# A change to a kernel

A Trainium2 kernel in raw Bass. Each change is traced through the code before it is run; then its result is given, and at the end why.

## The inputs

From the reference program:

~~~python
D_MODEL = 1024
BATCH = 1
SEQ = 256
DEPTH = 2
DEC_BATCH = 1
DEC_SEQ = 64
PAST_LEN = 512
CHUNK = 64
POOL_WINDOWS = (2, 4, 8, 16)
N_POOL_GROUPS = len(POOL_WINDOWS)
POOL_GW = D_MODEL // N_POOL_GROUPS
POOL_BUF = max(POOL_WINDOWS) - 1
WINDOW = 128
N_BACK = WINDOW // CHUNK
HEAD_DIM = 64
N_HEADS = D_MODEL // HEAD_DIM
N_KV_HEADS = 4
GROUP = N_HEADS // N_KV_HEADS
D_FF = 7 * D_MODEL // 2
N_EXPERTS = 8
TOP_K = 2
PLE_DIM = 256
EPS = 1e-6
N_A = DEPTH // 2
N_B = DEPTH - N_A
N_DENSE = (DEPTH + 1) // 2
N_MOE = DEPTH // 2
NEG = -1e30
kernel_name = 'yoco_pool_swa_sink_stream_step'
_drawn_inputs = setup_inputs
def setup_inputs(seed: int = 0) -> dict:
    key = jax.random.key(seed)
    ks = iter(jax.random.split(key, 40))
    f32 = jnp.float32
    def nrm(shape, scale=1.0):
        return jax.random.normal(next(ks), shape, f32) * scale
    kv_buf = _kv_buf_len()
    kvw = N_KV_HEADS * HEAD_DIM
    qw = N_HEADS * HEAD_DIM
    return {
        'x_prompt': nrm((BATCH, SEQ, D_MODEL)),
        'x_sample': nrm((DEC_BATCH, DEC_SEQ, D_MODEL)),
        'state_pool': nrm((N_A, DEC_BATCH, POOL_BUF, D_MODEL)),
        'cache_k': nrm((DEC_BATCH, kv_buf, N_KV_HEADS, HEAD_DIM)),
        'cache_v': nrm((DEC_BATCH, kv_buf, N_KV_HEADS, HEAD_DIM)),
        'p_prompt': nrm((DEPTH, BATCH, SEQ, PLE_DIM)),
        'p_sample': nrm((DEPTH, DEC_BATCH, DEC_SEQ, PLE_DIM)),
        'g_mix': 1.0 + nrm((DEPTH, D_MODEL), 0.05),
        'g_ffn': 1.0 + nrm((DEPTH, D_MODEL), 0.05),
        'g_ple': 1.0 + nrm((DEPTH, D_MODEL), 0.05),
        'g_kv': 1.0 + nrm((D_MODEL,), 0.05),
        'g_final': 1.0 + nrm((D_MODEL,), 0.05),
        'w_pool': nrm((N_A, N_POOL_GROUPS, POOL_GW, POOL_GW), POOL_GW ** -0.5),
        'pool_scale': 1.0 + nrm((N_A, D_MODEL), 0.1),
        'w_q': nrm((N_B, D_MODEL, qw), D_MODEL ** -0.5),
        'b_q': nrm((N_B, qw), 0.02),
        'w_k': nrm((D_MODEL, kvw), D_MODEL ** -0.5),
        'b_k': nrm((kvw,), 0.02),
        'w_v': nrm((D_MODEL, kvw), D_MODEL ** -0.5),
        'b_v': nrm((kvw,), 0.02),
        'w_o': nrm((N_B, qw, D_MODEL), qw ** -0.5),
        'sinks': nrm((N_B, N_HEADS), 0.5),
        'w1_dense': nrm((N_DENSE, D_MODEL, D_FF), D_MODEL ** -0.5),
        'w3_dense': nrm((N_DENSE, D_MODEL, D_FF), D_MODEL ** -0.5),
        'w2_dense': nrm((N_DENSE, D_FF, D_MODEL), D_FF ** -0.5),
        'w_router': nrm((N_MOE, D_MODEL, N_EXPERTS), D_MODEL ** -0.5),
        'b_router': nrm((N_MOE, N_EXPERTS), 0.01),
        'w1_moe': nrm((N_MOE, N_EXPERTS, D_MODEL, D_FF), D_MODEL ** -0.5),
        'w3_moe': nrm((N_MOE, N_EXPERTS, D_MODEL, D_FF), D_MODEL ** -0.5),
        'w2_moe': nrm((N_MOE, N_EXPERTS, D_FF, D_MODEL), D_FF ** -0.5),
        'w_ple_proj': nrm((DEPTH, PLE_DIM, D_MODEL), PLE_DIM ** -0.5),
        'w_ple_gate': nrm((DEPTH, D_MODEL, D_MODEL), D_MODEL ** -0.5),
    }
def setup_inputs(seed=0):
    import zlib
    import numpy as np
    out = dict(_drawn_inputs(seed))
    spreads = {}
    factors = {'g_ple': 2.957, 'b_q': 8.0, 'b_k': 3.053, 'sinks': 34.518, 'b_router': 4.858, 'b_v': 2.674}
    for name, (base, spread) in spreads.items():
        noise = np.random.default_rng([zlib.crc32(name.encode()), seed]).standard_normal(out[name].shape)
        drawn = base * np.exp(spread * noise) if base else spread * noise
        out[name] = __import__('jax').numpy.asarray(drawn.astype(out[name].dtype))
    for name, factor in factors.items():
        out[name] = (out[name] * factor).astype(out[name].dtype)
    return out
~~~

## The kernel

This version passes the check below. Parts that the changes do not touch are left out, as marked.

~~~python
import concourse.bass as bass
from concourse import mybir
from contextlib import ExitStack
F32 = mybir.dt.float32
F32R = mybir.dt.float32r
BF16 = mybir.dt.bfloat16
I32 = mybir.dt.int32
U32 = mybir.dt.uint32
ALU = mybir.AluOpType
ACT = mybir.ActivationFunctionType
AX = mybir.AxisListType
P = 128
D, TP, TS = 1024, 256, 64
T = TP + TS
KC = D // P
FF = 3584
FC = FF // P
NE = 8
# ... lines 19 to 24 left out
G_MIX0, G_FFN0, G_PLE0, G_KV, G_MIX1, G_FFN1, G_PLE1, G_FIN, POOL_SC, B_Q, B_K, B_V = range(12)
NVEC = 12
# ... lines 27 to 35 left out
Q_O = Q_Q + 4
Q_EMB = Q_O + 4
# ... lines 38 to 55 left out
def build(nc, A):
    ctx = ExitStack()
    with ctx:
        def sb(name, shape, dt=F32):
            return ctx.enter_context(nc.sbuf_tensor("s_" + name, shape, dt))
        def sem(name):
            return ctx.enter_context(nc.semaphore(name))
        PS = ctx.enter_context(nc.psum_tensor("PS", [P, 8, 512], F32))
# ... lines 64 to 67 left out
        G = sb("G", [P, FC * T])
        xT = sb("xT", [P, KC, T])
        hT = sb("hT", [P, KC, T])
        sq = sb("sq", [P, KC * T])
        pT = sb("pT", [P, 2 * T])
        vec = sb("vec", [P, NVEC, KC])
# ... lines 74 to 76 left out
        eps = sb("eps", [P, 1])
        ones = sb("ones", [P, P])
# ... lines 79 to 83 left out
        wr = sb("wr", [P, KC, NE])
        br = sb("br", [P, NE])
        lgT = sb("lgT", [NE, T])
        stdc, rsc = sb("stdc", [P, 3]), sb("rsc", [P, 3])
# ... lines 88 to 109 left out
        y_dram = nc.dram_tensor("y_dram", (T + P, D), F32, kind="Internal").ap()
        rows_dram = nc.dram_tensor("rows_dram", (T, D), F32, kind="Internal").ap()
# ... lines 112 to 119 left out
        xrows, hrows = view(G, 0, 3 * D, 3), view(G, 3 * D, 3 * D, 3)
        gB = view(G, 6 * D, D)
        steady, first = view(G, 7 * D, 4 * BAND, 4), view(G, 7 * D + 4 * BAND, 4 * BAND, 4)
        tail, head = view(G, 7 * D + 8 * BAND, 4 * TS, 4), view(G, 7 * D + 8 * BAND + 4 * TS, 16)
# ... lines 124 to 131 left out
        xw, yrows = view(G, 4 * T, KC * T, KC), view(G, 12 * T, 3 * D, 3)
        def squared(k):
            return sq3 if k < 5 else hT
        NKEY = TP + 128 + TS
# ... lines 136 to 143 left out
        hrow = view(G, pb0, 3 * D, 3)
        xrow = view(G, FC * T - D, D)
        yrow = view(G, pb0 - 640, D)
        yback = view(G, FC * T - 4 * D, 3 * D, 3)
# ... lines 148 to 151 left out
        x_loaded = [sem("x_loaded0"), sem("x_loaded1")]
        rows_loaded = [sem(f"rows_loaded{t}") for t in range(3)]
        g_loaded, ssq_ready, std3_ready, hrows_ready = sem("g_loaded"), sem("ssq_ready"), sem("std3_ready"), sem("hrows_ready")
        built, inv_ready, head_ready, bands, band_done = sem("built"), sem("inv_ready"), sem("head_ready"), sem("bands"), sem("band_done")
        vec_loaded, small_loaded, hist_loaded, p_loaded, cache_loaded = (sem(n) for n in (
            "vec_loaded", "small_loaded", "hist_loaded", "p_loaded", "cache_loaded"))
        raw_loaded = [sem(f"raw_loaded{s}") for s in range(NRAW)]
        pool_stored, kv_stored, y_stored = sem("pool_stored"), sem("kv_stored"), sem("y_stored")
        hi_ready, lo_ready, unit_done = sem("hi_ready"), sem("lo_ready"), sem("unit_done")
        slots_freed = sem("slots_freed")
# ... lines 162 to 167 stand in the diff
        silu_done, gu_ready, gh_ready, gl_ready = sem("silu_done"), sem("gu_ready"), sem("gh_ready"), sem("gl_ready")
        eple_ready, sig_ready = sem("eple_ready"), sem("sig_ready")
        k_ready, vT_ready, vt_done, v_ready, q_ready = (sem(n) for n in ("k_ready", "vT_ready", "vt_done", "v_ready", "q_ready"))
        masked, crossed = sem("masked"), sem("crossed")
        score_done, max_ready, exp_done, p_ready = sem("score_done"), sem("max_ready"), sem("exp_done"), sem("p_ready")
        pT_done, pT_ready, pv_done, oh_ready, ol_ready = sem("pT_done"), sem("pT_ready"), sem("pv_done"), sem("oh_ready"), sem("ol_ready")
        lgT_done, lgT_ready = sem("lgT_done"), sem("lgT_ready")
        lg_done, top_ready, gexp_ready, sel_ready, pos_done, routed = (sem(n) for n in (
            "lg_done", "top_ready", "gexp_ready", "sel_ready", "pos_done", "routed"))
        hrow_done, hrow_ready = sem("hrow_done"), sem("hrow_ready")
        ixs_ready, ixn_ready, empty_ready = sem("ixs_ready"), sem("ixn_ready"), sem("empty_ready")
        rows_stored, xrow_loaded, ix_ready, sn_ready, fetch_begun = sem("rows_stored"), sem("xrow_loaded"), sem("ix_ready"), sem("sn_ready"), sem("fetch_begun")
        msilu_done, gum_ready, t_done, th_ready, tl_ready = (sem(n) for n in ("msilu_done", "gum_ready", "t_done", "th_ready", "tl_ready"))
        P_ready, gath_done, xh_ready, xl_ready, slots_done, gs_ready = (sem(n) for n in (
            "P_ready", "gath_done", "xh_ready", "xl_ready", "slots_done", "gs_ready"))
        y_ready, y_summed, y_back, yT_done, y_added, stepped = (sem(n) for n in (
            "y_ready", "y_summed", "y_back", "yT_done", "y_added", "stepped"))
        number_ready, number_done, number_taken = sem("number_ready"), sem("number_done"), sem("number_taken")
        rs_ready, yfirst_ready, ysecond_ready = sem("rs_ready"), sem("yfirst_ready"), sem("ysecond_ready")
        PT_ready, yh_ready, yl_ready, scat_done, gate_ready, gpart_ready = (sem(n) for n in (
# ... lines 188 to 190 left out
        def _(sp):
# ... lines 192 to 203 left out
            for t in range(3):
                r = TS if t == 2 else P
# ... lines 206 to 210 left out
            sp.dma_start(vec[:, :, :], A["vec"]).then_inc(vec_loaded, 16)
            trunk(Q_UP + 1)
            for c in (0, 4):
                sp.dma_start(xT[:, c:c + 4, :], A["xT"][:, c * T:c * T + 4 * T].rearrange("p (k t) -> p k t", k=4)).then_inc(x_loaded[c // 4], 16)
# ... lines 215 to 218 left out
            sp.dma_start(wr[:, :, :], A["w_router"].rearrange("(k p) n -> p k n", p=P)).then_inc(small_loaded, 16)
# ... lines 220 to 244 left out
            for half in range(2):
                for t in range(3):
                    r = TS if t == 2 else P
                    o = 512 * half
                    sp.wait_ge(hrow_ready, 3 * half + t + 1)
# ... lines 250 to 278 left out
        def _(pool):
            pool.memset(ones[:, :], 1.0).then_inc(consts, 1)
            pool.memset(eps[:, :], EPS).then_inc(consts, 1)
            pool.iota(iota_i[:, :], pattern=[[1, 16]], base=1, channel_multiplier=0).then_inc(consts, 1)
            pool.dma_start(hrows[TS:TS + HIST, 2, :], A["hist"]).then_inc(hist_loaded, 16)
# ... lines 284 to 319 left out
            pool.memset(valid[TS:P, 2, :], 0.0).then_inc(consts, 1)
# ... lines 321 to 324 left out
            pool.dma_start(A["pool_sample"], hrows[TS - HIST:TS, 2, :]).then_inc(pool_stored, 16)
# ... lines 326 to 358 left out
        def _(act):
            act.sem_inc(sq_ready, KC)
            act.sem_inc(std_ready, 1)
            act.sem_inc(silu_done, 2)
            act.sem_inc(y_ready, 2)
            def hi(q, r=0):
# ... lines 365 to 367 left out
                for o in (0, UNIT // 2):
                    nc.scalar.activation(Sh[:, q % NSPL, o:o + UNIT // 2], raw[:, q % NRAW, o:o + UNIT // 2], ACT.Copy).then_inc(hi_ready, 1)
            tables = [0]
            def table(f):
                tables[0] += 1
                nc.scalar.activation(spare[:, tables[0]:tables[0] + 1], eps[:, :], f)
            def squares(k, c0, c1):
                for c in range(c0, c1):
                    act.wait_ge(x_ready, KC * (k - 1) + c + 1)
                    nc.scalar.activation(squared(k)[:, c, :], xT[:, c, :], ACT.Square).then_inc(sq_ready, 1)
            def root(k):
                act.wait_ge(stat_done, k + 1)
                nc.scalar.activation(std[:, :], PS[:, STATB[k], 0:T], ACT.Sqrt, bias=eps[:, :], scale=1.0 / D).then_inc(std_ready, 1)
            def root_columns(k):
                act.wait_ge(stat_done, k + 1)
                nc.scalar.activation(stdc[:, 0:2], PS[:, STATB[k], 0:2], ACT.Sqrt, bias=eps[:, :], scale=1.0 / D)
                nc.scalar.activation(stdc[0:TS, 2:3], PS[0:TS, STATB[k], 2:3], ACT.Sqrt, bias=eps[0:TS, :], scale=1.0 / D).then_inc(std_ready, 1)
            def weighted(g, k, c0, c1):
                out = hT if k == 4 else xw
                for c in range(c0, c1):
                    act.wait_ge(x_ready, KC * (k - 1) + c + 1)
                    nc.scalar.activation(out[:, c, :], xT[:, c, :], ACT.Copy, scale=vec[:, g, c:c + 1]).then_inc(h_ready, 1)
            def high_g(s, g, k, c0=0, c1=KC):
                for c in range(c0, c1):
                    act.wait_ge(x_ready, KC * (k - 1) + (c | (k == 1)) + 1)
                    nc.scalar.activation(operand(Ah, s, c), xT[:, c, :], ACT.Copy, scale=vec[:, g, c:c + 1]).then_inc(hh_ready, 1)
            act.wait_ge(consts, 2)
            table(ACT.Sqrt)
            for t in range(3):
                r = TS if t == 2 else P
                act.wait_ge(rows_loaded[t], 16)
                nc.scalar.activation(sq[0:r, D * (t % 2):D * (t % 2) + D], xrows[0:r, t, :], ACT.Square, accum_out=ssq[0:r, t:t + 1]).then_inc(ssq_ready, 1)
                act.wait_ge(ssq_ready, t + 1)
                nc.scalar.activation(std3[0:r, t:t + 1], ssq[0:r, t:t + 1], ACT.Sqrt, bias=eps[0:r, :], scale=1.0 / D).then_inc(std3_ready, 1)
            hi(0)
            for c in range(KC):
                act.wait_ge(band_done, c + 1)
                nc.scalar.activation(Ah3[:, c, :], PS[:, c, 0:T], ACT.Copy).then_inc(hh_ready, 1)
# ... lines 406 to 409 left out
            squares(1, 0, KC)
# ... lines 411 to 416 left out
            def high_gu(d, src):
                o = GUOFF[d]
                nc.scalar.activation(view(Ah, o, 2 * T), src, ACT.Copy).then_inc(gh_ready, 1)
# ... lines 420 to 445 left out
            table(ACT.Sqrt)
            act.wait_ge(p_loaded, 16)
            nc.scalar.activation(view(Ah, PA[0], 2 * T), pT[:, :], ACT.Copy).then_inc(ph_ready, 1)
            def embedding(layer, q, n):
                if n < KC - 1:
                    act.wait_ge(part_done, 7 * (15 + layer) + n + 1)
                else:
                    act.wait_ge(unit_done, q + 1)
                c = ORDS[layer][n]
                nc.scalar.activation(ep3s[layer][:, c, :], PS[:, EBANK[n] if layer else c, 0:T], ACT.Copy).then_inc(eple_ready, 1)
            def gate_phase(layer, k, s, g, q, r, ahead):
                for c in range(KC):
                    high_g(s, g, k, c, c + 1)
                    if not layer:
                        embedding(0, q, c)
                if ahead:
                    hi(q + 2, r)
                squares(k, 0, KC)
                table(ACT.Sqrt)
                if ahead:
                    hi(q + 3, r)
# ... lines 467 to 487 stand in the diff
                        act.wait_ge(hrow_done, 7 + t)
                        nc.scalar.activation(yrows[0:r, t, 0:512], PS[0:r, t, :], ACT.Copy, scale=rsc[0:r, t:t + 1]).then_inc(yfirst_ready, 1)
            gate_phase(0, 2, 2, G_PLE0, Q_PROJ, 0, True)
            act.wait_ge(unit_done, Q_PROJ + 5)
            high_g(3, G_KV, 3, 3, KC)
            squares(3, 0, KC)
            table(ACT.Sqrt)
# ... lines 495 to 506 left out
            for a in range(2):
                nc.scalar.activation(kTt[:, a, 0:TP], hT[:, a, 0:TP], ACT.Identity, bias=vec[:, B_K, a:a + 1])
                nc.scalar.activation(kTt[:, a, TP + 128:NKEY], hT[:, a, TP:T], ACT.Identity,
                                     bias=vec[:, B_K, a:a + 1]).then_inc(k_ready, 1)
            act.wait_ge(kvs_ready, 2)
            for a in range(2):
                nc.scalar.activation(vT[:, a, :], hT[:, 2 + a, :], ACT.Identity, bias=vec[:, B_V, a:a + 1]).then_inc(vT_ready, 1)
            hi(Q_V + 3)
            act.wait_ge(p_loaded, 32)
            nc.scalar.activation(view(Ah, PA[1], 2 * T), pT[:, :], ACT.Copy).then_inc(ph_ready, 1)
            def query(u):
                act.wait_ge(qs_ready, u + 1)
                for c in (2 * u, 2 * u + 1):
                    nc.scalar.activation(qT[:, c, :], hT[:, 4 + 2 * (u % 2) + c % 2, :], ACT.Identity, bias=vec[:, B_Q, c:c + 1]).then_inc(q_ready, 1)
                if u < 3:
                    hi(Q_Q + u + 3)
            def exps(j):
# ... lines 524 to 528 left out
                for h in range(2):
                    nc.scalar.activation(pp[:, b0 + h, 0:256], PS[:, b0 + h, 0:256], ACT.Exp, scale=0.125,
                                         bias=neg[:, h:h + 1], accum_out=acc[:, h:h + 1])
                    nc.scalar.activation(pp[:, b0 + h, 256:384], PS[:, b0 + h, 256:384], ACT.Exp, scale=0.125,
                                         bias=neg[:, 2 + h:3 + h], accum_out=acc[:, 2 + h:3 + h])
                nc.scalar.activation(psm[:, j % 2, 0:192].rearrange("p (b n) -> p b n", b=2), PS[:, b0:b0 + 2, 384:480], ACT.Exp,
                                     scale=0.125, bias=neg[:, 4:5], accum_out=acc[:, 4:5])
                nc.scalar.activation(st[:, o + 20:o + 25], st[:, o + 10:o + 15], ACT.Exp).then_inc(exp_done, 1)
            def high_o(j):
                act.wait_ge(pv_done, j + 1)
                nc.scalar.activation(Ah3[:, j, :], PS[:, PVBANK[j % 2], 0:T], ACT.Copy).then_inc(oh_ready, 1)
            table(ACT.Exp)
# ... lines 541 to 546 left out
            for j in range(KC):
                if 1 <= j < KC - 1:
                    exps(j + 1)
                for n in range(2):
                    act.wait_ge(pT_done, 2 * j + n + 1)
                    nc.scalar.activation(pTr[:, 2 * (j % 2) + n, :], PS[:, 5 + n, :], ACT.Copy).then_inc(pT_ready, 1)
                if j:
                    high_o(j - 1)
            high_o(KC - 1)
            hi(Q_O + 2)
            table(ACT.Sqrt)
            hi(Q_O + 3)
            for u in range(4):
                for c in (2 * u, 2 * u + 1):
                    squares(4, c, c + 1)
# ... lines 562 to 578 stand in the diff
            embedding(1, Q_EMB, 1)
            table(ACT.Silu)
            def high_x(hf, count):
                act.wait_ge(gath_done, count)
                nc.scalar.activation(view(Ah, 512 * hf, 512), PS[:, 1 + 3 * hf, :], ACT.Copy).then_inc(xh_ready, 1)
            hi(Q_O + 6)
            for n in range(2, KC):
                embedding(1, Q_EMB, n)
# ... lines 587 to 591 left out
            def turn(at, last):
                def high_t(b):
                    act.wait_ge(t_done, at(NBK) + (b + 1))
                    nc.scalar.activation(view(Ah, 1024 + 512 * (b % 2), 512), PS[:, 0, :], ACT.Copy).then_inc(th_ready, 1)
                for n in range(NU):
# ... lines 597 to 607 left out
                    if n == NU - 1:
# ... lines 609 to 612 left out
                        for hf in range(2):
                            if last:
                                nc.scalar.activation(view(ysh, 512 * hf, 512), PS[:, 6 + hf, :], ACT.Copy, scale=gs[:, 0:1]).then_inc(yh_ready, 1)
                            else:
                                nc.scalar.activation(yrow[:, 512 * hf:512 * hf + 512], PS[:, 6 + hf, :], ACT.Copy,
                                                     scale=gs[:, 0:1]).then_inc(y_ready, 1)
# ... lines 619 to 625 left out
        def _(pe):
            def mm(out, w, m, start, stop, **kw):
                return nc.tensor.matmul(out, w, m, start=start, stop=stop, **kw)
            def mm3(out, wh, wl, xh, xl, start, stop, **kw):
                mm(out, wh, xh, start, False, **kw)
                mm(out, wh, xl, False, False, **kw)
                return mm(out, wl, xh, False, stop, **kw)
# ... lines 633 to 641 left out
            def norm(k):
                pe.wait_ge(sum_ready, k)
                mm(PS[:, STATB[k], 0:T], ones[:, :], squared(k)[:, 0, :], True, True).then_inc(stat_done, 1)
            def norm_columns(k):
                pe.wait_ge(sum_ready, k)
                for t in range(3):
                    r = TS if t == 2 else P
                    last = mm(PS[0:r, STATB[k], t:t + 1], squared(k)[:, 0, P * t:P * t + r], ones[:, 0:1], True, True)
                last.then_inc(stat_done, 1)
            def banded(t, c):
                g, r = c // 2, TS + HIST if t == 2 else P
                o, n, w = ((0, BAND, first), (P, P, steady), (TP, TS, tail))[t]
                return mm(PS[:, c, o:o + n], hrows[0:r, t, P * c:P * c + P], w[0:r, g, 0:n], t == 0, t == 2, skip_group_check=True)
            pe.sem_inc(stat_done, 1)
# ... lines 656 to 680 left out
            def up_unit(j, r=0):
# ... lines 682 to 684 left out
                if own:
                    if j % 2:
                        pe.wait_ge(std_ready, 2)
# ... lines 688 to 705 left out
            def first_units():
# ... lines 707 to 712 left out
                pe.wait_ge(x_ready, 2)
# ... lines 714 to 717 left out
                pe.wait_ge(x_ready, 4)
# ... lines 719 to 751 left out
            def embed(layer, q, ns):
                wh, wl = unit(q, 2)
                pe.wait_ge(pl_ready, layer + 1)
                pAh, pAl = (view(x, PA[layer], 2 * T, 2) for x in (Ah, Al))
                for n in ns:
                    c = ORDS[layer][n]
                    bank = EBANK[n] if layer else c
                    if not layer:
                        pe.wait_ge(x_ready, KC + n + 1)
                    elif n < 6:
                        pe.wait_ge(hrow_ready, n + 1)
                    elif n == 7:
                        pe.wait_ge(eple_ready, KC + 2)
                    for i in range(2):
                        last = mm3(PS[:, bank, 0:T], wh[:, i, P * c:P * c + P], wl[:, i, P * c:P * c + P], pAh[:, i, :], pAl[:, i, :], i == 0, i == 1)
                    last.then_inc(unit_done if n == KC - 1 else part_done, 1)
            def gate_phase(layer, k, s, q, r):
                order = ORDS[layer]
                if not layer:
                    embed(layer, q, range(KC))
                for u in range(4):
                    wh, wl = unit(q + 1 + u, KC, r)
                    for f in range(2):
                        c = 2 * u + f
                        if c == 3:
                            pe.wait_ge(eple_ready, KC * layer + order.index(7) + 1)
                            norm(k)
                        if c == 7:
                            pe.wait_ge(std_ready, k + 1)
                        pe.wait_ge(eple_ready, KC * layer + order.index(c) + 1)
                        dense(PS[:, c, 0:T], wh, wl, f, Ah3, Al3, (hl_ready, KC * s)).then_inc(unit_done if f else half_done, 1)
                if layer:
                    def turned(t, c, bank):
                        r = TS if t == 2 else P
                        return nc.tensor.transpose(PS[0:r, bank, P * (c % 4):P * (c % 4) + P], xw[:, c, P * t:P * t + r], ident[:, :])
                    pe.wait_ge(h_ready, KC + 4)
                    for t in range(3):
# ... lines 789 to 802 stand in the diff
            chunk_by_chunk(Q_K, (0, 2), 3, kv_left)
            pe.wait_ge(gsc_ready, KC)
            norm(3)
            def scores(j):
                a, b0 = j // 4, 2 * (j % 2)
                def part(b, half, c0, cols, q0, keys):
                    o = 64 * b
                    return mm(PS[64 * half:64 * half + 64, b0 + b, c0:c0 + cols], qT[o:o + 64, j, q0:q0 + 64],
                              kTt[o:o + 64, a, keys:keys + cols], True, True, skip_group_check=True)
                def sample(b, half):
                    o = 64 * b
                    return mm(PS[o:o + 64, b0 + half, 384:480], qT[o:o + 64, j, TP:T],
                              kTt[o:o + 64, a, TP + 96 * half:TP + 96 * half + 96], True, True, skip_group_check=True)
# ... lines 816 to 829 left out
            for u in range(4):
# ... lines 831 to 837 left out
                if u == 1:
                    pe.wait_ge(std_ready, 4)
# ... lines 840 to 844 left out
                if u == 1:
                    pe.wait_ge(vT_ready, 2)
                    for t in range(3):
                        n = TS if t == 2 else P
# ... lines 849 to 863 left out
            def outputs(j):
# ... lines 865 to 868 left out
                for step in range(5):
                    for b in range(2):
                        o, h, bank = 64 * b, 2 * (j % 2) + b, PVBANK[j % 2]
                        vc = slice(64 * (2 * a + b), 64 * (2 * a + b) + 64)
                        if step < 2:
                            mm(PS[o:o + 64, bank, P:2 * P], vv[:, step, vc], pTr[:, h, P * step:P * step + P], step == 0, step == 1, skip_group_check=True)
                        elif step == 2:
                            mm(PS[o:o + 64, bank, 0:P], vv[:, 0, vc], pTr[:, h, 2 * P:3 * P], True, True, skip_group_check=True)
                        elif step == 3:
                            mm(PS[o:o + 64, bank, TP:T], vv[:, 3, vc], pTr[:, 2 * (j % 2), 384 + o:384 + o + 64], True, False, skip_group_check=True)
                        else:
                            last = mm(PS[o:o + 64, bank, TP:T], vv[0:64, 2, vc], pTr[0:64, 2 * (j % 2) + 1, 384 + o:384 + o + 64], False, True, skip_group_check=True)
                last.then_inc(pv_done, 1)
            for j in range(KC):
                if j < KC - 2:
                    pe.wait_ge(q_ready, j + 3)
                    pe.wait_ge(exp_done, j + 1)
                    scores(j + 2)
                transposed(j)
# ... lines 888 to 895 stand in the diff
                    last.then_inc(hrow_done, 1)
            for u in range(4):
                wh, wl = unit(Q_O + u, KC)
                if u >= 2:
                    pe.wait_ge(x_ready, 3 * KC + 2 * u - 2)
                for f in range(2):
                    dense(PS[:, 2 * (u % 2) + f, 0:T], wh, wl, f, Ah3, Al3, (ol_ready, 0)).then_inc(unit_done if f else half_done, 1)
            pe.wait_ge(h_ready, 4)
# ... lines 904 to 927 stand in the diff
                    for c in range(4):
                        last = nc.tensor.transpose(PS[:, 1 + 3 * hf, P * c:P * c + P], xrow[:, 512 * hf + P * c:512 * hf + P * c + P], ident[:, :])
                    last.then_inc(gath_done, 1)
            def slot_info():
# ... lines 932 to 943 stand in the diff
            pe.wait_ge(sn_ready, 1)
            gather(1)
            pe.wait_ge(eple_ready, KC + 8)
            pe.wait_ge(routed, 1)
            m = pe.value_load(extra[0:1, 0:1], min_val=0, max_val=2)
            def turn(at, last):
                def up(kind, b, h):
# ... lines 951 to 981 left out
                def earlier(c):
# ... lines 983 to 986 left out
                    for t in range(3):
                        r = TS if t == 2 else P
# ... lines 989 to 1013 left out
            for c in range(KC):
# ... lines 1015 to 1017 left out
                mm(PS[:, c, 0:T], ysh[:, o], PT[:, :], True, False)
                mm(PS[:, c, 0:T], ysl[:, o], PT[:, :], False, True).then_inc(scat_done, 1)
            gate_phase(1, 5, 5, Q_MOE + NU - 1, end)
        @block.vector
        def _(v):
# ... lines 1023 to 1027 left out
            def lo(q, r=0):
                for half in range(2):
                    v.wait_ge(hi_ready, r * (2 * NRAW) + (2 * q + half + 1))
                    o = half * (UNIT // 2)
# ... lines 1032 to 1036 left out
            def norm(k):
                v.wait_ge(std_ready, k + 1)
                link(nc.vector.reciprocal(rstd[:, :], std[:, :]))
            def low_g(s, g, c):
                v.wait_ge(hh_ready, KC * s + c + 1)
                nc.vector.scalar_tensor_tensor(out=operand(Al, s, c), in0=xT[:, c, :], scalar=vec[:, g, c:c + 1], in1=operand(Ah, s, c).bitcast(F32),
                                               op0=ALU.mult, op1=ALU.subtract).then_inc(hl_ready, 1)
            def tree(k):
                v.wait_ge(sq_ready, KC * k + KC)
                q3 = squared(k)
# ... lines 1047 to 1056 stand in the diff
            v.sem_inc(gu_ready, 2)
            v.sem_inc(tl_ready, 1)
            v.sem_inc(gum_ready, 1)
            v.wait_ge(consts, 3)
            link(nc.vector.tensor_copy(st[:, 0:16], iota_i[:, :]))
            nc.vector.reciprocal(inv[:, :], st[:, 0:16]).then_inc(inv_ready, 1)
            v.wait_ge(head_ready, 1)
            link(nc.vector.tensor_tensor(head, head, ident[:, 0:16], ALU.subtract))
            def band(g, w):
# ... lines 1066 to 1068 left out
                nc.vector.tensor_copy(tail[0:TS, g, :], steady[0:TS, g, 0:TS])
                nc.vector.tensor_copy(tail[TS:TS + HIST, g, :], steady[TS:TS + HIST, g, BAND - TS:BAND]).then_inc(bands, 1)
            def normed(t):
                r = TS if t == 2 else P
# ... lines 1073 to 1075 left out
                nc.vector.scalar_tensor_tensor(out=hrows[0:r, t, :], in0=xrows[0:r, t, :], scalar=rs[0:r, t:t + 1], in1=gB[0:r, :],
                                               op0=ALU.mult, op1=ALU.mult).then_inc(hrows_ready, 1)
# ... lines 1078 to 1090 left out
            for c in range(KC):
# ... lines 1092 to 1101 left out
                nc.vector.scalar_tensor_tensor(out=xT[:, c, :], in0=PS[:, c, 0:T], scalar=vec[:, POOL_SC, c:c + 1],
                                               in1=xT[:, c, :], op0=ALU.mult, op1=ALU.add).then_inc(x_ready, 1)
# ... lines 1104 to 1110 left out
            def glu_dense(r, b, out):
                bank = 6 if isinstance(r, int) and r == 0 and b == 1 else 2
                v.wait_ge(silu_done, r * 6 + (2 * b + 4))
                nc.vector.tensor_tensor(sg, sg, rstd2, ALU.mult).then_inc(sgr_ready, 1)
                v.wait_ge(sgr_ready, r * 3 + (b + 1))
                v.wait_ge(unit_done, r * 6 + (Q_UP + 2 * b + 2))
                nc.vector.tensor_tensor(out, sg, PS[:, bank:bank + 2, 0:T], ALU.mult).then_inc(gu_ready, 2)
            def gate_scaled(r, b):
# ... lines 1119 to 1121 left out
                nc.vector.tensor_tensor(gmt, PS[:, bank:bank + 2, 0:T], rstd2, ALU.mult).then_inc(gm_ready, 1)
# ... lines 1123 to 1156 left out
            for c in range(KC):
# ... lines 1158 to 1161 left out
                nc.vector.tensor_tensor(xT[:, c, :], xT[:, c, :], PS[:, (c + 4) % 8, 0:T], ALU.add).then_inc(x_ready, 1)
                if c:
                    low_g(2, G_PLE0, c - 1)
            low_g(2, G_PLE0, KC - 1)
            def gate_phase(layer, k, s, g, q, r, ahead):
                if ahead:
                    lo(q + 2, r)
                tree(k)
                if ahead:
# ... lines 1171 to 1176 stand in the diff
                        else:
                            v.wait_ge(half_done, 12 * layer + c // 2 + 1)
                        nc.vector.tensor_tensor(sig[:, c % 2, :], PS[:, c, 0:T], rstd[:, :], ALU.mult).then_inc(gsc_ready, 1)
                    if c:
                        d = c - 1
                        v.wait_ge(eple_ready, KC * layer + ORDS[layer].index(d) + 1)
                        v.wait_ge(sig_ready, KC * layer + d + 1)
                        link(nc.vector.tensor_tensor(gtm[:, d % 2, :], sig[:, d % 2, :], ep3s[layer][:, d, :], ALU.mult))
                        nc.vector.tensor_tensor(xT[:, d, :], xT[:, d, :], gtm[:, d % 2, :], ALU.add).then_inc(x_ready, 1)
                    if c == 2:
                        lo(q + 4, r)
                    if ahead and c in (4, 6):
# ... lines 1189 to 1195 stand in the diff
                low_g(3, G_KV, c)
            tree(3)
            lo(Q_GATE + 6)
            for c in range(KC):
                low_g(4, G_MIX1, c)
            norm(3)
            for a in range(2):
                nc.vector.tensor_tensor(hT[:, 2 * a:2 * a + 2, :], PS[:, 2 * a:2 * a + 2, 0:T], rstd2, ALU.mult).then_inc(kvs_ready, 1)
# ... lines 1204 to 1207 left out
            def query_scaled(u):
# ... lines 1209 to 1211 left out
                nc.vector.tensor_tensor(hT[:, 4 + 2 * (u % 2):6 + 2 * (u % 2), :], PS[:, QBANK[u]:QBANK[u] + 2, 0:T], rstd2,
                                        ALU.mult).then_inc(qs_ready, 1)
# ... lines 1214 to 1220 left out
            nc.vector.tensor_copy(vv[0:TS, 2, :], PS[0:TS, 1, 0:256]).then_inc(v_ready, 1)
# ... lines 1222 to 1232 left out
            def maxima(j):
# ... lines 1234 to 1239 left out
                link(nc.vector.scalar_tensor_tensor(out=mx, in0=mx, scalar=0.125, in1=sinks[:, 5 * j:5 * j + 5], op0=ALU.mult, op1=ALU.max))
                nc.vector.tensor_scalar(neg, mx, -1.0, None, ALU.mult)
                nc.vector.tensor_tensor(ds_, sinks[:, 5 * j:5 * j + 5], mx, ALU.subtract).then_inc(max_ready, 1)
            def probabilities(j):
# ... lines 1244 to 1248 left out
                nc.vector.tensor_scalar(psm[:, j % 2, 0:192], psm[:, j % 2, 0:192], acc[:, 4:5], None, ALU.mult)
                for h in range(2):
                    nc.vector.tensor_scalar(pp[:, b0 + h, 0:256], pp[:, b0 + h, 0:256], acc[:, h:h + 1], None, ALU.mult)
                    nc.vector.tensor_scalar(pp[:, b0 + h, 256:384], pp[:, b0 + h, 256:384], acc[:, 2 + h:3 + h], None, ALU.mult).then_inc(p_ready, 1)
# ... lines 1253 to 1268 left out
            for u in range(4):
                for c in (2 * u, 2 * u + 1):
# ... lines 1271 to 1274 left out
                    nc.vector.tensor_tensor(xT[:, c, :], xT[:, c, :], PS[:, c % 4, 0:T], ALU.add).then_inc(x_ready, 1)
                    if c >= 2:
                        added(4, c - 1)
# ... lines 1278 to 1280 left out
            v.wait_ge(std_ready, 5)
# ... lines 1282 to 1305 left out
            nc.vector.tensor_tensor(sel[:, :, :], eq[:, :, :], valid[:, :, :], ALU.mult).then_inc(sel_ready, 1)
# ... lines 1307 to 1327 left out
            def place_slots(count):
                nc.vector.scalar_tensor_tensor(out=empty[:, :], in0=sn[:, 0:1], scalar=0.0, in1=slot[:, :],
                                               op0=ALU.is_ge, op1=ALU.mult).then_inc(empty_ready, 1)
# ... lines 1331 to 1342 left out
            link(nc.vector.tensor_tensor(rt[:, :, 1], rt[:, :, 1], rt[:, :, 0], ALU.mult))
            nc.vector.tensor_tensor(gate[:, :, :], gate[:, :, :], column(0), ALU.mult)
            link(nc.vector.tensor_tensor(oh[:, :, :], oh[:, :, :], column(1), ALU.mult))
# ... lines 1346 to 1369 left out
            def turn(at, last, following=None):
# ... lines 1371 to 1374 left out
                for n in range(NU):
                    kind, b = SEQ[n // 2]
                    if n % 2 and kind == "u":
                        v.wait_ge(msilu_done, at(NBK) + (b + 1))
                        v.wait_ge(unit_done, at(NU) + (Q_MOE + n + 1))
                        nc.vector.tensor_tensor(gum[:, b % 2, :], sgm[:, b % 2, :], PS[:, 3 + 2 * (b % 2), :], ALU.mult).then_inc(gum_ready, 1)
                    if n % 2 == 0 and kind == "u" and b:
                        low_t(b - 1)
                    if last:
                        if n == 0:
                            nc.vector.tensor_scalar(PT[:, :], iota[:, :], -float(T), sn[:, 0:1], ALU.add, ALU.is_equal).then_inc(PT_ready, 1)
                        if n % 2 == 0 and 0 <= n - NBACK < 2 * KC:
                            c = (n - NBACK) // 2
                            v.wait_ge(yT_done, c + 1)
                            nc.vector.tensor_tensor(xT[:, c, :], xT[:, c, :], PS[:, 1, 0:T], ALU.add).then_inc(y_added, 1)
# ... lines 1390 to 1405 left out
                    if n == NU - 1:
                        if last:
                            for hf in range(2):
                                v.wait_ge(yh_ready, hf + 1)
                                nc.vector.scalar_tensor_tensor(out=view(ysl, 512 * hf, 512), in0=PS[:, 6 + hf, :], scalar=gs[:, 0:1],
                                                               in1=view(ysh, 512 * hf, 512).bitcast(F32),
                                                               op0=ALU.mult, op1=ALU.subtract).then_inc(yl_ready, 1)
# ... lines 1413 to 1418 left out
                turn(lambda k: i * k, False, (i + 1) % NE)
            turn(lambda k: m * (NE * k) + (NE - 1) * k, True)
            for c in range(KC):
                v.wait_ge(scat_done, c + 1)
                nc.vector.tensor_tensor(xT[:, c, :], xT[:, c, :], PS[:, c, 0:T], ALU.add).then_inc(x_ready, 1)
                if c:
                    low_g(5, G_PLE1, c - 1)
# ... lines 1426 to 1433 stand in the diff
            v.sem_inc(rs_ready, 1)
            for t in range(3):
                r = TS if t == 2 else P
                v.wait_ge(hrow_done, 10 + t)
                nc.vector.tensor_scalar(yrows[0:r, t, 512:D], PS[0:r, 3 + t, :], rsc[0:r, t:t + 1], None, ALU.mult).then_inc(ysecond_ready, 1)
def kernel(**inputs):
    import numpy as np
# ... lines 1441 to 1459 left out
    def rows(w, n):
        return w.reshape(n, -1, P, w.shape[1]).transpose(0, 2, 1, 3).reshape(n, P, UNIT)
    def columns(w, u):
        return rows(w[:, 256 * u:256 * u + 256], 1)
    wq = a["w_q"][0].reshape(D, 16, 64)[:, heads].reshape(D, D)
    wo = a["w_o"][0].reshape(16, 64, D)[heads].reshape(D, D)
    moe = np.empty((NE, NU, P, UNIT), a["w1_moe"].dtype)
    for n in range(NU):
        kind, b = SEQ[n // 2]
        h = n % 2
        if kind == "d":
            o = 512 * b + 256 * h
            moe[:, n] = rows(a["w2_moe"][0][:, o:o + 256].reshape(NE * 256, D), NE)
        else:
            w = a["w1_moe" if kind == "g" else "w3_moe"][0][:, 512 * h:512 * h + 512, 512 * b:512 * b + 512]
            moe[:, n] = rows(w.reshape(NE * 512, 512), NE)
    ins = {
        "x_rows": np.concatenate([a["x_prompt"][0], a["x_sample"][0]], 0),
        "g_rows": np.broadcast_to(a["g_mix"][0], (P, D)),
        "xT": np.concatenate([a["x_prompt"][0], a["x_sample"][0]], 0).T.reshape(KC, P, T).transpose(1, 0, 2).reshape(P, KC * T),
        "pT": np.concatenate([a["p_prompt"][:, 0], a["p_sample"][:, 0]], 1).transpose(0, 2, 1),
        "hist": a["state_pool"][0, 0],
        "vec": np.stack(vecs, 1),
# ... lines 1483 to 1486 left out
        "w_trunk": np.concatenate(
            [rows(a["w_pool"][0].reshape(D, 256), 1)]
            + [columns(a[w][0], u) for u in range(NUP) for w in ("w1_dense", "w3_dense")]
            + [rows(a["w2_dense"][0], NUP), rows(a["w_ple_proj"][0], 1)] + [columns(a["w_ple_gate"][0], u) for u in range(4)]
            + [rows(a["w_k"], 1), rows(a["w_v"], 1)] + [columns(wq, u) for u in range(4)] + [columns(wo, u) for u in range(4)]
            + [rows(a["w_ple_proj"][1], 1)] + [columns(a["w_ple_gate"][1], u) for u in range(4)], 0),
        "w_moe": moe.reshape(NE * NU, P, UNIT), "w_router": a["w_router"][0],
    }
    outs = {"y": (T, D), "pool_prompt": (HIST, D), "pool_sample": (HIST, D), "kT_prompt": (256, 128), "kT_sample": (256, 128),
# ... lines 1496 to 1512 left out
~~~

## The check

Each version is built for the chip and then run in the instruction-level simulator with its race detector on. The run must end, and the outputs must be finite and agree with the reference within bounds. A version can fail by a data race, a semaphore race, a deadlock, NaN or inf, wrong values, a read of memory that it has not written, or a refusal by the build. The simulator fills memory that was never written with NaN and refuses most reads of bytes that still belong to an earlier tile.

## Change 1, to the kernel above

~~~diff
--- before.py
+++ after.py
@@ -162,6 +162,7 @@
         half_done, part_done, kv_left = sem("half_done"), sem("part_done"), sem("kv_left")
         consts, chain = sem("consts"), sem("chain")
         sq_ready, stat_done, std_ready, x_ready = sem("sq_ready"), sem("stat_done"), sem("std_ready"), sem("x_ready")
+        last_square, last_weighted = sem("last_square"), sem("last_weighted")
         sum_ready, sgr_ready, gm_ready, gsc_ready, kvs_ready, qs_ready = (sem(n) for n in ("sum_ready", "sgr_ready", "gm_ready", "gsc_ready", "kvs_ready", "qs_ready"))
         h_ready, hh_ready, hl_ready = sem("h_ready"), sem("hh_ready"), sem("hl_ready")
         ph_ready, pl_ready = sem("ph_ready"), sem("pl_ready")
@@ -467,21 +468,24 @@
                 hi(q + 4, r)
                 root(k)
                 for c in range(KC):
+                    if layer and c == KC - 1:
+                        squares(k + 1, c - 2, c - 1)
+                        weighted(G_FIN, k + 1, c - 2, c - 1)
                     act.wait_ge(gsc_ready, KC * layer + c + 1)
                     nc.scalar.activation(sig[:, c % 2, :], sig[:, c % 2, :], ACT.Sigmoid).then_inc(sig_ready, 1)
                     if ahead and c in (3, 5):
                         hi(q + 5 + (c - 3) // 2, r)
                     if ahead and c >= 5:
                         high_g(3, G_KV, 3, c - 5, c - 4)
-                    if layer and c >= 2:
+                    if layer and 2 <= c < KC - 1:
                         squares(k + 1, c - 2, c - 1)
                         weighted(G_FIN, k + 1, c - 2, c - 1)
                 if layer:
-                    for c in (KC - 2, KC - 1):
-                        squares(k + 1, c, c + 1)
-                        weighted(G_FIN, k + 1, c, c + 1)
+                    squares(k + 1, KC - 2, KC - 1)
                     table(ACT.Sqrt)
-                    root_columns(k + 1)
+                    act.wait_ge(stat_done, k + 2)
+                    nc.scalar.activation(stdc[:, 0:2], PS[:, 6:8, 0], ACT.Sqrt, bias=eps[:, :], scale=1.0 / D)
+                    nc.scalar.activation(stdc[0:TS, 2:3], PS[0:TS, 6, 1:2], ACT.Sqrt, bias=eps[0:TS, :], scale=1.0 / D).then_inc(std_ready, 1)
                     act.wait_ge(rs_ready, 2)
                     for t in range(3):
                         r = TS if t == 2 else P
@@ -562,17 +566,18 @@
                     weighted(G_FFN1, 4, c, c + 1)
                 if u < 2:
                     hi(Q_O + u + 4)
-            act.wait_ge(lgT_done, 1)
-            nc.scalar.activation(lgT[:, :], PS[0:NE, 1, 0:T], ACT.Copy).then_inc(lgT_ready, 1)
             root_columns(4)
             act.wait_ge(rs_ready, 1)
             for n in range(6):
                 half, t = n // 3, n % 3
                 r = TS if t == 2 else P
+                if n == 3:
+                    table(ACT.Exp)
+                    act.wait_ge(lgT_done, 1)
+                    nc.scalar.activation(lgT[:, :], PS[0:NE, 1, 0:T], ACT.Copy).then_inc(lgT_ready, 1)
                 act.wait_ge(hrow_done, n + 1)
                 nc.scalar.activation(hrow[0:r, t, 512 * half:512 * half + 512], PS[0:r, EBANK[n], :], ACT.Copy,
                                      scale=rsc[0:r, t:t + 1]).then_inc(hrow_ready, 1)
-            table(ACT.Exp)
             act.wait_ge(top_ready, 1)
             nc.scalar.activation(rt[:, :, 1], rt[:, :, 0], ACT.Exp).then_inc(gexp_ready, 1)
             embedding(1, Q_EMB, 0)
@@ -789,14 +794,29 @@
                         for c in range(4):
                             last = turned(t, c, t)
                         last.then_inc(hrow_done, 1)
-                    pe.wait_ge(h_ready, KC + 7)
+                    pe.wait_ge(h_ready, KC + 6)
                     for t in range(3):
-                        for c in range(4, 7):
+                        for c in (4, 5):
                             turned(t, c, 3 + t)
+                    def summed(t, c, start, stop):
+                        r = TS if t == 2 else P
+                        return mm(PS[0:r, 6 + t % 2, t // 2:t // 2 + 1], squared(k + 1)[:, c, P * t:P * t + r], ones[:, 0:1], start, stop)
                     pe.wait_ge(gsc_ready, KC * 2)
-                    norm_columns(k + 1)
-                    pe.wait_ge(h_ready, KC + 8)
+                    pe.wait_ge(sum_ready, k + 1)
+                    for t in range(2):
+                        summed(t, 0, True, False)
+                    pe.wait_ge(sq_ready, KC * (k + 1) + KC - 1)
+                    for t in range(2):
+                        summed(t, KC - 2, False, False)
+                    pe.wait_ge(last_square, 1)
+                    for t in range(2):
+                        summed(t, KC - 1, False, True)
+                    summed(2, 0, True, False)
+                    summed(2, KC - 2, False, False)
+                    summed(2, KC - 1, False, True).then_inc(stat_done, 1)
+                    pe.wait_ge(last_weighted, 2)
                     for t in range(3):
+                        turned(t, 6, 3 + t)
                         turned(t, 7, 3 + t).then_inc(hrow_done, 1)
             gate_phase(0, 2, 2, Q_PROJ, 0)
             pe.wait_ge(gsc_ready, 4)
@@ -888,8 +908,8 @@
                 if j:
                     outputs(j - 1)
             outputs(KC - 1)
-            def rows(half):
-                for t in range(3):
+            def rows(half, blocks=(0, 1, 2)):
+                for t in blocks:
                     r = TS if t == 2 else P
                     for q in range(4):
                         last = nc.tensor.transpose(PS[0:r, EBANK[3 * half + t], P * q:P * q + P], hT[:, 4 * half + q, P * t:P * t + r], ident[:, :])
@@ -904,24 +924,29 @@
             rows(0)
             pe.wait_ge(small_loaded, 48)
             pe.wait_ge(h_ready, 6)
-            for k in range(KC):
-                if k >= 6:
-                    pe.wait_ge(h_ready, k + 1)
-                last = mm(PS[0:NE, 1, 0:T], wr[:, k, :], hT[:, k, :], k == 0, k == KC - 1)
+            def logits(k):
+                return mm(PS[0:NE, 1, 0:T], wr[:, k, :], hT[:, k, :], k == 0, k == KC - 1)
+            logits(0)
+            norm_columns(4)
+            for k in range(1, KC):
+                pe.wait_ge(h_ready, k + 1)
+                last = logits(k)
             last.then_inc(lgT_done, 1)
-            norm_columns(4)
+            rows(1, (0,))
             pe.wait_ge(lgT_ready, 1)
             for t in range(3):
                 r = TS if t == 2 else P
                 last = nc.tensor.transpose(PS[0:r, 1, NE * t:NE * t + NE], lgT[:, P * t:P * t + r], ident[0:NE, 0:NE])
             last.then_inc(lg_done, 1)
-            rows(1)
+            rows(1, (1, 2))
+            embed(1, Q_EMB, range(1))
             pe.wait_ge(sel_ready, 1)
             for t in range(4):
                 for i in range(min(t, 2) + 1):
                     w = trib if i == t else onesb
                     last = mm(PS[:, 1, 8 * t:8 * t + 8], w[:, :], sel[:, i, :], i == 0, i == min(t, 2))
             last.then_inc(pos_done, 1)
+            embed(1, Q_EMB, range(1, 2))
             def gather(count):
                 pe.wait_ge(xrow_loaded, count * 16)
                 for hf in range(2):
@@ -932,12 +957,11 @@
                 for t in range(3):
                     last = mm(PS[:, 1, 0:5], Pm[:, t, :], tg[:, t, :], t == 0, t == 2)
                 last.then_inc(slots_done, 1)
-            embed(1, Q_EMB, range(1))
             pe.wait_ge(number_ready, 1)
             for t in range(3):
                 last = mm(PS[:, 1, 0:2], Pm[:, t, :], tg[:, t, 0:2], t == 0, t == 2)
             last.then_inc(number_done, 1)
-            embed(1, Q_EMB, range(1, KC))
+            embed(1, Q_EMB, range(2, KC))
             pe.wait_ge(P_ready, 1)
             slot_info()
             pe.wait_ge(eple_ready, KC + 1)
@@ -1047,10 +1071,10 @@
                 for n in (4, 2):
                     link(nc.vector.tensor_tensor(q3[:, 0:n, :], q3[:, 0:n, :], q3[:, n:2 * n, :], ALU.add))
                 nc.vector.tensor_tensor(q3[:, 0, :], q3[:, 0, :], q3[:, 1, :], ALU.add).then_inc(sum_ready, 1)
-            def added(k, c):
+            def added(k, c, last=KC - 1):
                 v.wait_ge(sq_ready, KC * k + c + 1)
                 ins = nc.vector.tensor_tensor(squared(k)[:, 0, :], squared(k)[:, 0, :], squared(k)[:, c, :], ALU.add)
-                if c < KC - 1:
+                if c < last:
                     link(ins)
                 else:
                     ins.then_inc(sum_ready, 1)
@@ -1171,6 +1195,9 @@
                     lo(q + 3, r)
                 norm(k)
                 for c in range(KC + 1):
+                    if layer and c == KC - 1:
+                        added(k + 1, 4, 5)
+                        added(k + 1, 5, 5)
                     if c < KC:
                         if c % 2:
                             v.wait_ge(unit_done, r * NRAW + (q + 2 + c // 2))
@@ -1189,7 +1216,7 @@
                         lo(q + 5 + (c - 4) // 2, r)
                     if ahead and c >= 6:
                         low_g(3, G_KV, c - 6)
-                    if layer and c >= 4:
+                    if layer and 4 <= c < KC - 1:
                         added(k + 1, c - 3)
             gate_phase(0, 2, 2, G_PLE0, Q_PROJ, 0, True)
             for c in range(3, KC):
@@ -1426,8 +1453,10 @@
             low_g(5, G_PLE1, KC - 1)
             lo(Q_MOE + NU - 1 + NSPL, m * (NE * RND) + (NE - 1) * RND)
             gate_phase(1, 5, 5, G_PLE1, Q_MOE + NU - 1, m * (NE * RND) + (NE - 1) * RND, False)
-            added(6, KC - 2)
-            added(6, KC - 1)
+            v.wait_ge(x_ready, 6 * KC)
+            nc.vector.tensor_tensor(squared(6)[:, KC - 1, :], xT[:, KC - 1, :], xT[:, KC - 1, :], ALU.mult).then_inc(last_square, 1)
+            for c in (KC - 2, KC - 1):
+                nc.vector.tensor_scalar(xw[:, c, :], xT[:, c, :], vec[:, G_FIN, c:c + 1], None, ALU.mult).then_inc(last_weighted, 1)
             v.wait_ge(std_ready, 7)
             nc.vector.reciprocal(rsc[:, 0:2], stdc[:, 0:2])
             link(nc.vector.reciprocal(rsc[0:TS, 2:3], stdc[0:TS, 2:3]))
~~~

### Trace

1. Hunks in order.
 - Two semaphores are added, `last_square` and `last_weighted`.
 - ACT `gate_phase`: for layer 1, chunk 5's square and weighting move before the c=7 sigmoid wait. Chunk 6 is only squared and chunk 7 leaves ACT. The root reads PSUM banks 6 and 7.
 - ACT routing: the `lgT` copy and `table(ACT.Exp)` move to n == 3 of the row loop.
 - PE `gate_phase`: transposes of chunks 4,5 wait `KC + 6`. Statistics become sums of chunks 0, 6, 7 in banks 6/7, and chunks 6,7 are transposed last.
 - PE `rows` takes blocks; `norm_columns(4)` sits between logits 0 and 1. Row block 3 precedes the `lgT_ready` wait, and embeds 0 and 1 move up.
 - Vector: `added` takes `last`. Chunks 4,5 are added at c=7. The tail computes square 7 and xw chunks 6,7.

2. Does ACT still cover every chunk? For layer 1, k=5, c=2..6 gives chunks 0..4, c=7 gives chunk 5, and after the loop chunk 6 is squared. `sq_ready` starts at 8, gains 8 for each k=1..5 to reach 48, then ends at 55. `h_ready` gains 8 at k=4 and then 6, ending at 14. The printed later waits are `h_ready` KC+4=12 and KC+6=14, and `sq_ready` 6*8+7=55. None asks for the old 16 or 56.

3. Can the c=7 trip deadlock? ACT at c=7 waits `x_ready` 40+5+1=46. Vector gives it at its c=6 trip with d=5, which needs `sig_ready` 8+6=14, the c=5 sigmoid, already passed. Vector at c=7 runs `added(6, 4, 5)`, waiting `sq_ready` 53 (ACT's c=6 trip), and `added(6, 5, 5)`, waiting 54 (ACT's start of c=7, before its wait for gsc 16). Vector then issues gsc 16 and ACT goes on. There is no cycle.

4. Is the sum complete? Vector adds 1, 2, 3 at c=4, 5, 6, then 4 and 5, the latter raising `sum_ready` to 6. PE waits `k + 1` = 6. Chunk 0 then holds squares 0..5. PE adds chunk 6 after `sq_ready` 55 and chunk 7 after `last_square` 1. All eight are counted once. Chunk 4 is `link`ed because `c < last` is 4 < 5.

5. Do the PSUM groups damage each other? t=0 is bank 6 column 0, t=1 bank 7 column 0, t=2 bank 6 column 1. Groups 0 and 1 are open together but in separate banks. Group 2 starts after group 0's stop on the same in-order engine. The Trainium skill's PSUM page says a start clears the bank's written bits and not its data, so column 0 survives: nothing accumulates on it again. The gate results in banks 6 and 7 were read by Vector before `gsc_ready` 16, which PE awaits.

6. Does ACT read the right cells? `PS[:, 6:8, 0]` is [128,2] with a 512-element step: tokens blocks 0 and 1, into `stdc[:, 0:2]`. `PS[0:TS, 6, 1:2]` is block 2. fp32 in PSUM is readable by ScalarE. It waits `stat_done` 7, raised on the last summed matmul; initial 1 plus six norms agrees. Matmuls complete in order, so all three groups have landed. PE then writes banks 3..5 only, so no bank is shared with this read.

7. Are the early transposes of chunks 4,5 safe over gate banks 3..5? `h_ready` 14 is raised by ACT after its wait for gsc 15, so Vector has finished reading bank 5 (gsc 14), and 3 and 4 before it. xw chunks 4 and 5 are written by `h_ready` 14. The claim holds.

8. The Vector tail: it waits `x_ready` 48, its own last addition, then reads xT 7 and writes `squared(6)[:, 7]`, which is hT since 6 is not below 5. Were old readers of hT 7 finished? `tree(5)` on Vector read it before its `sum_ready`, and ACT's squares of k=5 were awaited by `sq_ready` 48. xw chunks 6,7 are written by Vector alone, after `x_ready` 48 covers chunks 6 and 7; PE waits `last_weighted` 2. Each write carries an increment and no other engine raises these semaphores. The form `tensor_scalar(out, in, AP, None, mult)` is already used for `yrows`. xw regions were formerly written by ACT at x 47/48, so Vector now writes no earlier than that. Row transposes of chunks 6 and 7 then give `hrow_done` 10..12, as waited.

9. Routing: does `norm_columns(4)` break the open logits group in bank 1? STATB is left out. However, the earlier version issued it after the logits without waiting for `lgT_ready`, while ACT copied bank 1 after it could already have run; bank 1 would have overwritten logit columns 0..2. So STATB[4] differs from 1. Might its bank still hold an output projection result? It waits `sum_ready` 4, which follows square 7 and so all eight xT additions that read banks 0..3. Closed.

10. `rows(1, (0,))` before `lgT_ready`: hT 4..7 are ready by `h_ready` 8. EBANK[3] could be STATB[4]'s bank only if the earlier order was already unprotected, since ACT read the root after giving `lgT_ready`. The bank's other former readers are behind `h_ready` 8. `rows(1, (1, 2))` brings `hrow_done` to 6 as before.

11. Does ACT's new order cycle? It now waits `rs_ready` 1 before the `lgT` copy, so Vector must raise `rs_ready` before it needs `lg_done`. Printed is `v.wait_ge(std_ready, 5)`; the following lines are left out. `std_ready` 5 depends on `stat_done` 5, raised by `norm_columns(4)`, which does not depend on `lgT_ready`. ACT n=0..2 needs `hrow_done` 1..3 from `rows(0)`. At n=3 `lgT_done` needs only `h_ready` 8. Nothing printed closes a loop.

12. Embeds moved before `sel_ready` and before number work: `unit(Q_EMB, 2)` needs the high part, which ACT gives as `hi(Q_O + u + 4)` at u=0, since Q_EMB = Q_O+4. The matching low part on Vector is in left-out lines; the three lines 1278 to 1280 stand where it would fit, but this is not shown. n=0 and n=1 wait `hrow_ready` 1 and 2, given by ACT before `top_ready`. `part_done` still counts n in order, and n=7 still follows `eple_ready` KC+2, which ACT can reach after `gexp_ready`. n=0's bank is consumed before `gather` through the `eple_ready` KC+1 wait.

13. Activation table: Sqrt is done in `root_columns(4)` before `table(ACT.Exp)`. The copies following are Copy, which the Trainium skill's ScalarE page puts in every set. In the final phase the two roots follow `table(ACT.Sqrt)`.

14. Weighing: no printed access lacks an order, and the counts 7, 16, 55, 14 and 48 agree. The riskiest new access is PE's read of square 7 written by Vector, closed by `pe.wait_ge(last_square, 1)`. The residual risk is a deadlock through unseen Vector lines around `rs_ready` and `lo(Q_EMB)`. The forecast is that the version passes.

Verdict before the run: it passes the check (chance of passing: 84 in 100).

### Result

The version passed the check.

## Why change 1 passed

A near version failed with a data race:

~~~text
RaceCondition: Single-core race (core 0)
READ(s_hT) without proper synchronization with prior op WRITE(s_hT) which is Activation instruction #349, but this READ is only synchronized with Activation instructions through #348.
Prior Instruction I-1819 : ACT Activation wait:S[x_ready]>=32 out=[dt.float32@s_hT_set+2240:[[2560, 128], [1, 320]]] in=[dt.float32@s_xT_set+2240:[[2560, 128], [1, 320]], 0, dt.float32@s_vec_set+47:[[96, 128], [1, 1]], 0] func=ActivationFunctionType.Copy  update:S[h_ready]++1
[cut]
~~~

From that version to this one:

~~~diff
--- before.py
+++ after.py
@@ -930,4 +930,5 @@
             norm_columns(4)
             for k in range(1, KC):
+                pe.wait_ge(h_ready, k + 1)
                 last = logits(k)
             last.then_inc(lgT_done, 1)
~~~

`norm_columns(4)` now stands between `logits(0)` and the other seven. Before it, PE has only `pe.wait_ge(h_ready, 6)`. The semaphore starts at 0 and `weighted(G_FFN1, 4, c, c + 1)` adds one per chunk, so that covers hT chunks 0 to 5. The `sum_ready` wait inside `norm_columns(4)` reaches further: that sum needs the square of chunk 7. ACT issues this square just before weighting chunk 7. One write stays uncovered, hT chunk 7. The loop's `pe.wait_ge(h_ready, k + 1)` asks for 8 at k = 7 and closes it.

The near version lacks exactly that line. Its message names an ACT Copy writing `s_hT` at +2240, which is 7 × 320, chunk 7, scaled from `s_vec`, waiting `x_ready` 32 and raising `h_ready`. The read is ordered only through #348, while the write is #349. #348 is likely the square of chunk 7. The reader is likely `logits(7)`; the message does not name it. The rule comes from the message and the code: a consumer on another engine must be synchronized through the write itself, and an increment of the instruction before it is not enough.

On a chip. No chip run of this version is shown, and a pass in the simulator leaves that open.

The trace in hindsight. The forecast was right. Steps 2 to 8 decided it: they closed the final norm with counts that recount correctly (55, 14, 48, 7). The place the near version broke was hardly tested. Steps 10 and 11 use `h_ready` 8 as given, and never quote the loop wait that supplies it or ask whether `norm_columns(4)` alone would cover hT chunk 7. One clause is too strong: step 11 says that at n=3 `lgT_done` needs only `h_ready` 8, but `norm_columns(4)` now stands before `logits(1)`, so `lgT_done` also needs `sum_ready` 4. This does no harm, because ACT has by then passed its `stat_done` wait in `root_columns(4)`, which already needs that sum. Step 9 (STATB[4] is not bank 1), step 10 (EBANK[3] and its former readers), step 11 (`rs_ready`) and step 12 (the low part of Q_EMB) rested on left-out lines or inference. The pass settles for the simulator that none of them deadlocks or races.

To carry over. When a norm or other work is moved into a matmul loop that had its own producer waits, check for the last chunk that PE's waits reach the write itself, since a statistic's wait may reach only the instruction before it.
